# PEER expert gathers on the GpSimd queue: U-row fetches of one step interleaved with V-row fetches of the step before

A Trainium2 kernel in raw Bass, reviewed for correctness before it was run.

## The reference

~~~python
import jax, jax.numpy as jnp
from jax import lax
import numpy as np
D_MODEL = 1024
BATCH = 1
SEQ = 256
DEPTH = 2
GRID_W = 64
CTX_LEN = 256
N_MOD = 6
EPS = 1e-6
N_EVEN = (DEPTH + 1) // 2
N_ODD = DEPTH // 2
MLA_HEADS = 8
MLA_NOPE = 64
MLA_ROPE = 32
MLA_V = 64
MLA_Q_RANK = 256
MLA_KV_RANK = 128
MLA_SCALE = (MLA_NOPE + MLA_ROPE) ** -0.5
CONV_CH = 512
CONV_WIDTH = 31
AB_IN = MLA_Q_RANK + MLA_KV_RANK + MLA_ROPE + 2 * CONV_CH
AB_MIX = MLA_HEADS * MLA_V + CONV_CH
ROPE_BASE = 10000.0
Q_BLOCK = 128
HG_HEADS = 8
HG_DK = 128
HG_DV = D_MODEL // HG_HEADS
HG_F = HG_HEADS * HG_DK
HG_V = HG_HEADS * HG_DV
HG_IN = 3 * HG_F + 2 * HG_V
HG_CHUNK = 64
PEER_HEADS = 8
PEER_NKEYS = 128
PEER_EXPERTS = PEER_NKEYS * PEER_NKEYS
PEER_QDIM = 256
PEER_HALF = PEER_QDIM // 2
PEER_TOPK = 16
PEER_BLOCK = 128
kernel_name = 'hybrid_mla_conformer_hgrn2_peer_block'
def rms_norm(x, g):
    xf = x.astype(jnp.float32)
    y = xf * lax.rsqrt(jnp.mean(xf * xf, axis=-1, keepdims=True) + EPS)
    return (y * g.astype(jnp.float32)).astype(x.dtype)
def layer_norm(x, g, b):
    xf = x.astype(jnp.float32)
    mu = jnp.mean(xf, axis=-1, keepdims=True)
    xc = xf - mu
    y = xc * lax.rsqrt(jnp.mean(xc * xc, axis=-1, keepdims=True) + EPS)
    return (y * g.astype(jnp.float32) + b.astype(jnp.float32)).astype(x.dtype)
def modulate(h, shift, scale):
    return h * (1 + scale) + shift
def axial_rope_tables(n_tokens):
    rows = n_tokens // GRID_W
    row = jnp.repeat(jnp.arange(rows, dtype=jnp.float32), GRID_W)
    col = jnp.tile(jnp.arange(GRID_W, dtype=jnp.float32), rows)
    axis_dim = MLA_ROPE // 2
    inv = ROPE_BASE ** (-jnp.arange(0, axis_dim, 2, dtype=jnp.float32) / axis_dim)
    ang = jnp.concatenate([row[:, None] * inv, col[:, None] * inv], axis=-1)
    return jnp.cos(ang), jnp.sin(ang)
def apply_rope(x, cos, sin):
    xp = x.astype(jnp.float32).reshape(x.shape[:-1] + (x.shape[-1] // 2, 2))
    x0, x1 = xp[..., 0], xp[..., 1]
    out = jnp.stack([x0 * cos - x1 * sin, x0 * sin + x1 * cos], axis=-1)
    return out.reshape(x.shape).astype(x.dtype)
def mla_queries(cq, q_g, w_uq):
    B, T = cq.shape[:2]
    return (rms_norm(cq, q_g) @ w_uq).reshape(B, T, MLA_HEADS, MLA_NOPE + MLA_ROPE)
def mla_keys_values(ckv, k_rope, kv_g, w_ukv):
    B, T = ckv.shape[:2]
    kv = (rms_norm(ckv, kv_g) @ w_ukv).reshape(B, T, MLA_HEADS, MLA_NOPE + MLA_V)
    k = jnp.concatenate([kv[..., :MLA_NOPE], jnp.broadcast_to(k_rope[:, :, None, :], (B, T, MLA_HEADS, MLA_ROPE))], axis=-1)
    return k, kv[..., MLA_NOPE:]
def attend(q, k, v):
    s = jnp.einsum('bqhd,bkhd->bhqk', q, k).astype(jnp.float32) * MLA_SCALE
    p = jax.nn.softmax(s, axis=-1).astype(v.dtype)
    return jnp.einsum('bhqk,bkhd->bqhd', p, v)
def blocked_attention(q, k, v):
    B, T, H, dq = q.shape
    nb = T // Q_BLOCK
    qb = q.reshape(B, nb, Q_BLOCK, H, dq).transpose(1, 0, 2, 3, 4)
    ob = lax.map(lambda qi: attend(qi, k, v), qb)
    return ob.transpose(1, 0, 2, 3, 4).reshape(B, T, H, v.shape[-1])
def conformer_conv(u, conv_w, conv_b, ln_g, ln_b):
    a, gt = jnp.split(u, 2, axis=-1)
    y = a * jax.nn.sigmoid(gt)
    y = lax.conv_general_dilated(y, conv_w[:, None, :], window_strides=(1,),
                                 padding=[(CONV_WIDTH // 2, CONV_WIDTH // 2)],
                                 dimension_numbers=('NWC', 'WIO', 'NWC'),
                                 feature_group_count=CONV_CH) + conv_b
    return jax.nn.silu(layer_norm(y, ln_g, ln_b))
def mla_conv_mixer(h, hc, need_ctx_out, w_in, q_g, w_uq, kv_g, w_ukv, conv_w, conv_b, ln_g, ln_b, w_out):
    B, T = h.shape[:2]
    splits = [MLA_Q_RANK, MLA_Q_RANK + MLA_KV_RANK, MLA_Q_RANK + MLA_KV_RANK + MLA_ROPE]
    cq, ckv, kr, cu = jnp.split(h @ w_in, splits, axis=-1)
    cqc, ckvc, krc, cuc = jnp.split(hc @ w_in, splits, axis=-1)
    cos, sin = axial_rope_tables(T)
    q = mla_queries(cq, q_g, w_uq)
    q = jnp.concatenate([q[..., :MLA_NOPE], apply_rope(q[..., MLA_NOPE:], cos[:, None], sin[:, None])], axis=-1)
    k, v = mla_keys_values(ckv, apply_rope(kr, cos, sin), kv_g, w_ukv)
    kc, vc = mla_keys_values(ckvc, krc, kv_g, w_ukv)
    o = blocked_attention(q, jnp.concatenate([kc, k], axis=1), jnp.concatenate([vc, v], axis=1))
    y = jnp.concatenate([o.reshape(B, T, -1), conformer_conv(cu, conv_w, conv_b, ln_g, ln_b)], axis=-1) @ w_out
    if not need_ctx_out:
        return y, None
    oc = attend(mla_queries(cqc, q_g, w_uq), kc, vc)
    yc = jnp.concatenate([oc.reshape(B, hc.shape[1], -1), conformer_conv(cuc, conv_w, conv_b, ln_g, ln_b)], axis=-1) @ w_out
    return y, yc
def hgrn_lower_bounds(lb_param):
    p = jax.nn.softmax(lb_param.astype(jnp.float32), axis=0)
    cum = jnp.cumsum(p, axis=0)
    return cum - cum[0]
def gla_chunked(q, k, v, logf, s0):
    B, T, H, DK = q.shape
    DV = v.shape[-1]
    C = HG_CHUNK
    n = T // C
    q, k, v, logf = [a.reshape(B, n, C, H, a.shape[-1]) for a in (q, k, v, logf)]
    b = jnp.cumsum(logf, axis=2)
    b_last = b[:, :, -1:]
    q_in = q * jnp.exp(b)
    k_in = k * jnp.exp(-b)
    k_out = k * jnp.exp(b_last - b)
    mask = jnp.tril(jnp.ones((C, C), dtype=bool))
    a = jnp.where(mask, jnp.einsum('bnthk,bnshk->bnhts', q_in, k_in), 0.0)
    o_intra = jnp.einsum('bnhts,bnshv->bnthv', a, v)
    ds = jnp.einsum('bnshk,bnshv->bnhkv', k_out, v)
    decay = jnp.exp(b_last[:, :, 0])
    def step(s, inp):
        d, dsn = inp
        return d[..., None] * s + dsn, s
    s_final, s_prev = lax.scan(step, s0, (jnp.moveaxis(decay, 1, 0), jnp.moveaxis(ds, 1, 0)))
    s_prev = jnp.moveaxis(s_prev, 0, 1)
    o_inter = jnp.einsum('bnthk,bnhkv->bnthv', q_in, s_prev)
    return (o_intra + o_inter).reshape(B, T, H, DV), s_final
def hgrn_mixer(h, hc, layer_idx, need_ctx_out, w_in, lb_param, norm_g, w_out):
    lb = hgrn_lower_bounds(lb_param)[layer_idx]
    def heads(a, d):
        return a.reshape(a.shape[:2] + (HG_HEADS, d))
    def prep(hh):
        p = (hh @ w_in).astype(jnp.float32)
        q, zf, zb, i, g = jnp.split(p, [HG_F, 2 * HG_F, 3 * HG_F, 3 * HG_F + HG_V], axis=-1)
        ff = lb[0] + (1.0 - lb[0]) * jax.nn.sigmoid(zf)
        fb = lb[1] + (1.0 - lb[1]) * jax.nn.sigmoid(zb)
        fwd = (heads(jnp.log(ff), HG_DK), heads(1.0 - ff, HG_DK))
        bwd = (heads(jnp.log(fb), HG_DK), heads(1.0 - fb, HG_DK))
        return heads(q, HG_DK), heads(i, HG_DV), g, fwd, bwd
    def flip(a):
        return jnp.flip(a, axis=1)
    def readout(o, g, dtype):
        on = rms_norm(o, jnp.ones((HG_DV,), jnp.float32)).reshape(o.shape[:2] + (HG_V,))
        return ((on * norm_g * jax.nn.silu(g)).astype(dtype)) @ w_out
    B = h.shape[0]
    s0 = jnp.zeros((B, HG_HEADS, HG_DK, HG_DV), jnp.float32)
    qc, ic, gc, (lfc, kfc), (lbc, kbc) = prep(hc)
    oc_f, sc_f = gla_chunked(qc, kfc, ic, lfc, s0)
    oc_b, sc_b = gla_chunked(flip(qc), flip(kbc), flip(ic), flip(lbc), s0)
    q, i, g, (lf, kf), (lbk, kb) = prep(h)
    o_f, _ = gla_chunked(q, kf, i, lf, sc_f)
    o_b, _ = gla_chunked(flip(q), flip(kb), flip(i), flip(lbk), sc_b)
    y = readout(o_f + flip(o_b), g, h.dtype)
    if not need_ctx_out:
        return y, None
    return y, readout(oc_f + flip(oc_b), gc, hc.dtype)
def peer_ffn(h, w_q, sub_keys, u, v):
    shp = h.shape
    x = h.reshape(-1, shp[-1])
    n = x.shape[0]
    q = (x @ w_q).reshape(n, PEER_HEADS, 2, PEER_HALF)
    s = jnp.einsum('nhpd,hpkd->nhpk', q, sub_keys).astype(jnp.float32)
    sv, si = lax.top_k(s, PEER_TOPK)
    cand = (sv[:, :, 0, :, None] + sv[:, :, 1, None, :]).reshape(n, PEER_HEADS, PEER_TOPK * PEER_TOPK)
    cidx = (si[:, :, 0, :, None] * PEER_NKEYS + si[:, :, 1, None, :]).reshape(n, PEER_HEADS, PEER_TOPK * PEER_TOPK)
    top_s, pos = lax.top_k(cand, PEER_TOPK)
    eidx = jnp.take_along_axis(cidx, pos, axis=-1)
    gate = jax.nn.softmax(top_s, axis=-1).astype(x.dtype)
    nb = n // PEER_BLOCK
    def block(args):
        xb, eb, gb = args
        act = jax.nn.gelu(jnp.einsum('nd,nhkd->nhk', xb, u[eb]), approximate=False)
        return jnp.einsum('nhk,nhkd->nd', gb * act, v[eb])
    y = lax.map(block, (x.reshape(nb, PEER_BLOCK, shp[-1]),
                        eidx.reshape(nb, PEER_BLOCK, PEER_HEADS, PEER_TOPK),
                        gate.reshape(nb, PEER_BLOCK, PEER_HEADS, PEER_TOPK)))
    return y.reshape(shp)
def setup_inputs(seed: int = 0) -> dict:
    key = jax.random.key(seed)
    ks = iter(jax.random.split(key, 32))
    def nrm(shape, scale):
        return jax.random.normal(next(ks), shape, jnp.float32) * scale
    def gain(shape):
        return 1.0 + nrm(shape, 0.02)
    d = D_MODEL
    return {
        'x': nrm((BATCH, SEQ, d), 1.0),
        'c': nrm((BATCH, d), 1.0),
        'ctx': nrm((BATCH, CTX_LEN, d), 1.0),
        'c_ctx': nrm((d,), 1.0),
        'ada_w': nrm((DEPTH, d, N_MOD * d), 0.5 * d ** -0.5),
        'ada_b': nrm((DEPTH, N_MOD * d), 0.02),
        'norm1_g': gain((DEPTH, d)),
        'norm2_g': gain((DEPTH, d)),
        'ab_w_in': nrm((N_EVEN, d, AB_IN), d ** -0.5),
        'mla_q_norm_g': gain((N_EVEN, MLA_Q_RANK)),
        'mla_w_uq': nrm((N_EVEN, MLA_Q_RANK, MLA_HEADS * (MLA_NOPE + MLA_ROPE)), MLA_Q_RANK ** -0.5),
        'mla_kv_norm_g': gain((N_EVEN, MLA_KV_RANK)),
        'mla_w_ukv': nrm((N_EVEN, MLA_KV_RANK, MLA_HEADS * (MLA_NOPE + MLA_V)), MLA_KV_RANK ** -0.5),
        'conv_w': nrm((N_EVEN, CONV_WIDTH, CONV_CH), CONV_WIDTH ** -0.5),
        'conv_b': nrm((N_EVEN, CONV_CH), 0.02),
        'conv_ln_g': gain((N_EVEN, CONV_CH)),
        'conv_ln_b': nrm((N_EVEN, CONV_CH), 0.02),
        'ab_w_out': nrm((N_EVEN, AB_MIX, d), AB_MIX ** -0.5),
        'hg_w_in': nrm((N_ODD, d, HG_IN), d ** -0.5),
        'hg_lower_bound': nrm((DEPTH, 2, HG_F), 0.1),
        'hg_norm_g': gain((N_ODD, HG_V)),
        'hg_w_out': nrm((N_ODD, HG_V, d), HG_V ** -0.5),
        'peer_w_q': nrm((DEPTH, d, PEER_HEADS * PEER_QDIM), d ** -0.5),
        'peer_sub_keys': nrm((DEPTH, PEER_HEADS, 2, PEER_NKEYS, PEER_HALF), PEER_HALF ** -0.5),
        'peer_u': nrm((DEPTH, PEER_EXPERTS, d), d ** -0.5),
        'peer_v': nrm((DEPTH, PEER_EXPERTS, d), 0.25),
        'final_norm_g': gain((d,)),
    }
def reference(x, c, ctx, c_ctx, ada_w, ada_b, norm1_g, norm2_g, ab_w_in, mla_q_norm_g, mla_w_uq,
              mla_kv_norm_g, mla_w_ukv, conv_w, conv_b, conv_ln_g, conv_ln_b, ab_w_out, hg_w_in,
              hg_lower_bound, hg_norm_g, hg_w_out, peer_w_q, peer_sub_keys, peer_u, peer_v, final_norm_g):
    xc = ctx
    sc = jax.nn.silu(c)
    scc = jax.nn.silu(c_ctx)
    for l in range(DEPTH):
        need_ctx = l < DEPTH - 1
        mod = jnp.split((sc @ ada_w[l] + ada_b[l])[:, None, :], N_MOD, axis=-1)
        modc = jnp.split(scc @ ada_w[l] + ada_b[l], N_MOD, axis=-1)
        h = modulate(rms_norm(x, norm1_g[l]), mod[0], mod[1])
        hc = modulate(rms_norm(xc, norm1_g[l]), modc[0], modc[1])
        if l % 2 == 0:
            e = l // 2
            y, yc = mla_conv_mixer(h, hc, need_ctx, ab_w_in[e], mla_q_norm_g[e], mla_w_uq[e], mla_kv_norm_g[e],
                                   mla_w_ukv[e], conv_w[e], conv_b[e], conv_ln_g[e], conv_ln_b[e], ab_w_out[e])
        else:
            o = l // 2
            y, yc = hgrn_mixer(h, hc, l, need_ctx, hg_w_in[o], hg_lower_bound, hg_norm_g[o], hg_w_out[o])
        x = x + mod[2] * y
        h2 = modulate(rms_norm(x, norm2_g[l]), mod[3], mod[4])
        x = x + mod[5] * peer_ffn(h2, peer_w_q[l], peer_sub_keys[l], peer_u[l], peer_v[l])
        if need_ctx:
            xc = xc + modc[2] * yc
            hc2 = modulate(rms_norm(xc, norm2_g[l]), modc[3], modc[4])
            xc = xc + modc[5] * peer_ffn(hc2, peer_w_q[l], peer_sub_keys[l], peer_u[l], peer_v[l])
    return rms_norm(x, final_norm_g)
_drawn_inputs = setup_inputs
def setup_inputs(seed=0):
    import zlib
    import numpy as np
    out = dict(_drawn_inputs(seed))
    spreads = {}
    factors = {'ctx': 3.041,
     'norm1_g': 5.707,
     'norm2_g': 6.083,
     'mla_q_norm_g': 8.0,
     'mla_kv_norm_g': 8.0,
     'conv_b': 8.0,
     'conv_ln_g': 8.0,
     'conv_ln_b': 8.0,
     'hg_lower_bound': 3.781,
     'hg_norm_g': 8.0,
     'final_norm_g': 2.8}
    for name, (base, spread) in spreads.items():
        noise = np.random.default_rng([zlib.crc32(name.encode()), seed]).standard_normal(out[name].shape)
        drawn = base * np.exp(spread * noise) if base else spread * noise
        out[name] = __import__('jax').numpy.asarray(drawn.astype(out[name].dtype))
    for name, factor in factors.items():
        out[name] = (out[name] * factor).astype(out[name].dtype)
    return out
~~~

## The kernel before

This version passed the check below.

Parts that the change does not touch are left out, as marked.

~~~python
import concourse.bass as bass
from concourse import mybir
from contextlib import ExitStack
FP32 = mybir.dt.float32
U32 = mybir.dt.uint32
ALU = mybir.AluOpType
ACT = mybir.ActivationFunctionType
AX = mybir.AxisListType.X
P = 128
D = 1024
KT = D // P
T = 256
N2 = 2 * T
EPS = 1e-6
MOD_TILES = 6 * KT
HEADS = 8
NOPE, ROPE, VDIM = 64, 32, 64
QK = NOPE + ROPE
MLA_SCALE = QK ** -0.5
CONV_T = 4
TAPS = 31
HALO = TAPS // 2
CHUNK = 64
TOPK = 16
RING = 4
SLOTS = 8
NEG = -3.0e38
C_ID, C_MASK, C_IOTA, C_COS, C_SIN, C_END = 0, 128, 384, 400, 656, 912
# ... lines 29 to 44 left out
def build(nc, t, out):
    with ExitStack() as whole:
        def sem(name):
            return whole.enter_context(nc.semaphore(name))
        def sb(name, shape, dt=FP32, ctx=whole):
            return ctx.enter_context(nc.sbuf_tensor(name, shape, dt))
        def ps(name, shape, ctx):
            return ctx.enter_context(nc.psum_tensor(name, shape, FP32))
# ... lines 53 to 71 left out
        def load_tile(sp, name, i, j, g):
            if not (isinstance(g, int) and g < RING):
                sp.wait_ge(acc_ready, g - (RING - 1))
            src = t[name][i] if isinstance(i, int) else \
                t[name][bass.ds(i, 1), :, :].rearrange("a p n -> p (a n)")
            sp.dma_start(wring[:, j, :], src).then_inc(w_loaded[j], 16)
        def lin_loads(sp, which):
            name, n = lin[which]
            g0 = first[name]
            if n > RING:
                with sp.Fori(0, n // RING - 1) as it:
                    for j in range(RING):
                        load_tile(sp, name, it * RING + (RING + j), j, it * RING + (g0 + RING + j))
            if which + 1 < len(lin):
                for j in range(RING):
                    load_tile(sp, lin[which + 1][0], j, j, g0 + n + j)
        def lin_matmuls(pe, which, psum, rhs, n_cols, after=None):
            name, n = lin[which]
            g0 = first[name]
# ... lines 91 to 103 left out
            else:
                with pe.Fori(0, n // RING) as it:
                    trip(it)
        def lin_evac(eng, which, one):
            name, n = lin[which]
            g0 = first[name]
            with eng.Fori(0, n // RING) as it:
                for j in range(RING):
                    eng.wait_ge(acc_ready, it * RING + (g0 + j + 1))
                    one(it * RING + j, j).then_inc(acc_free, 1)
        def lin_done(eng, which, tiles=None):
            name, n = lin[which]
            eng.wait_ge(acc_free, RING + first[name] + (tiles or n))
# ... lines 117 to 119 left out
        GROUPS = 6 * D // 512
        FIRST = RING
# ... lines 122 to 135 left out
        def first_modulation(aw):
            with ExitStack() as c:
                rows = sb("rows", [P, FIRST, 512], ctx=c)
                pm = ps("pm", [P, FIRST, 512], c)
# ... lines 140 to 142 left out
                def _(sp):
# ... lines 144 to 156 left out
                    sp.wait_ge(s_xT, 16)
                @block.gpsimd
                def _(pool):
                    nc.gpsimd.memset(ones[:], 1.0)
                @block.scalar
                def _(act):
# ... lines 163 to 197 left out
        def norm_phase(tag, src, dst, cols, l, w):
            n = norms["done"]
            norms["done"] += 1
            with ExitStack() as c:
                sq = sb(f"{tag}_sqb", [P, KT, cols], ctx=c)
                rs = sb(f"{tag}_rsb", [P, cols], ctx=c)
                pn = ps(f"{tag}_pn", [P, 512], c)
                block = c.enter_context(nc.Block())
                def affine(eng, k):
                    for c2 in range(cols // T):
                        part = dst[:, k, c2 * T:(c2 + 1) * T]
                        if l is None:
                            a, b = vecs[:, V_FIN + k:V_FIN + k + 1], 0.0
                        else:
                            a, b = gainT[:, l, w, k, c2:c2 + 1], modT[:, l, 3 * w, k, c2:c2 + 1]
                        if eng is nc.scalar:
                            last = eng.activation(part, part, ACT.Identity, scale=a, bias=b)
                        elif l is None:
                            last = eng.tensor_scalar(part, part, a, None, ALU.mult)
                        else:
                            last = eng.tensor_scalar(part, part, a, b, ALU.mult, ALU.add)
# ... lines 219 to 248 left out
        def residual_evac(psum, cols, l, part):
            def one(i, j):
                for c2 in range(cols // T):
                    span = slice(c2 * T, (c2 + 1) * T)
                    last = nc.vector.scalar_tensor_tensor(
                        out=xT[:, bass.ds(i, 1), span], in0=psum[:, j:j + 1, span],
                        scalar=modT[:, l, part, bass.ds(i, 1), c2:c2 + 1].rearrange("p a c -> p (a c)"),
                        in1=xT[:, bass.ds(i, 1), span], op0=ALU.mult, op1=ALU.add)
                return last
            return one
        with ExitStack() as c0:
            mix = sb("mix", [P, KT, N2], ctx=c0)
            with ExitStack() as c1:
                cT = sb("cT", [P, 12, N2], ctx=c1)
                with ExitStack() as c:
                    hT = sb("hT0", [P, KT, N2], ctx=c)
                    aw = sb("aw", [P, RING, KT * 512], ctx=c)
# ... lines 266 to 275 left out
                    def _(sp):
                        lin_loads(sp, 0)
                    @block.gpsimd
                    def _(pool):
                        for n, g in enumerate(later):
                            if n >= RING:
                                pool.wait_ge(m_used, n - RING + 1)
                                pool.dma_start(aw[:, n % RING, :], t["ada_w"][g]).then_inc(m_loaded[n % RING], 16)
                    @block.vector
                    def _(dve):
                        for n in range(len(later)):
# ... lines 287 to 292 left out
                            for k in range(KT):
                                for x in range(2):
                                    w, to = aw[:, n % RING, k * 512:(k + 1) * 512], part[:, n % RING, x, :]
                                    if k == 0:
                                        ins = nc.vector.tensor_scalar(to, w, scT[:, k, x:x + 1], None, ALU.mult)
                                    else:
                                        dve.wait_ge(m_part, (n * KT + k - 1) * 2 + x + 1)
# ... lines 300 to 320 left out
                    def _(act):
                        lin_evac(act, 0, lambda i, j: nc.scalar.copy(cT[:, bass.ds(i, 1), :], pl[:, j:j + 1, :]))
                mla_phase(nc, t, sem, sb, ps, cT, mix, cst, vecs, ones, ident,
                          (V_QG, V_KVG, V_CB, V_LNG, V_LNB), scT, mod_finish)
            with ExitStack() as c:
                pl = ps("pl1", [P, RING, 512], c)
                block = c.enter_context(nc.Block())
# ... lines 328 to 336 left out
        cond.close()
        u_loaded = [sem(f"u_loaded{j}") for j in range(SLOTS)]
        v_loaded = [sem(f"v_loaded{j}") for j in range(SLOTS)]
        def peer_layer(l, cols):
            which = {0: 2, 1: 6}[l]
            peer_phase(nc, t, sem, sb, ps, xT, modT, cst, ident, l, cols, norm_phase, lin_loads, first[lin[which][0]],
                       w_loaded, wring, acc_ready, acc_free, which, u_loaded, v_loaded, l * HEADS * N2 // P)
        peer_layer(0, N2)
        hgrn_phase(nc, t, sem, sb, ps, xT, modT, cst, vecs, ones, ident, norm_phase, lin_loads,
                   lin_matmuls, lin_evac, lin_done, residual_evac, V_HGN)
        peer_layer(1, T)
        s_out = sem("s_out")
        with ExitStack() as c:
            yT = sb("yT", [P, KT, T], ctx=c)
            norm_phase("nf", xT, yT, T, None, None)
            block = c.enter_context(nc.Block())
            @block.sync
# ... lines 354 to 356 left out
def mla_phase(nc, t, sem, sb, ps, cT, mix, cst, vecs, ones, ident, cols, scT, mod_finish):
    V_QG, V_KVG, V_CB, V_LNG, V_LNB = cols
    rope_rows = slice(NOPE, QK)
    with ExitStack() as c:
        Q = sb("Q", [QK, HEADS, N2], ctx=c)
        K = sb("K", [QK, HEADS, N2], ctx=c)
        V = sb("V", [P, 4, HEADS * VDIM], ctx=c)
        gated = sb("gated", [P, CONV_T, 2, T + 2 * HALO], ctx=c)
        convw = sb("convw", [P, CONV_T, TAPS], ctx=c)
        GROUPS = 6 * D // 512
# ... lines 367 to 371 left out
        s_act, s_pe, s_dve, s_pool = sem("mla_act"), sem("mla_pe"), sem("mla_dve"), sem("mla_pool")
        s_q, s_qe, s_k, s_ke, s_v = (sem(f"mla_{x}") for x in ("q", "qe", "k", "ke", "v"))
        with ExitStack() as c2:
            wuq = sb("wuq", [P, 2, HEADS * P], ctx=c2)
# ... lines 376 to 379 left out
            QS = sb("QS", [QK, HEADS, T], ctx=c2)
            KS = sb("KS", [QK, N2], ctx=c2)
            KR = sb("KR", [QK, N2], ctx=c2)
# ... lines 383 to 387 left out
            def _(sp):
# ... lines 389 to 392 left out
                for j in range(2):
                    sp.dma_start(aw[:, j, :], t["ada_w"][GROUPS + j]).then_inc(m1_loaded[j], 16)
            @block.gpsimd
            def _(pool):
                nc.gpsimd.memset(rows[:], 0.0)
                nc.gpsimd.memset(gated[:], 0.0).then_inc(s_pool, 1)
            @block.scalar
            def _(act):
# ... lines 401 to 408 left out
                for m in range(4):
                    act.wait_ge(s_v, m + 1)
                    nc.scalar.copy(V[:, m, :], pq[:, (HEADS + m) % 3, :]).then_inc(s_qe, 1)
            @block.tensor
            def _(pe):
# ... lines 414 to 432 left out
                for m in range(4):
                    pe.wait_ge(s_qe, HEADS + m - 2)
                    nc.tensor.matmul(pq[:, (HEADS + m) % 3, :], lat[:, 2, m * P:(m + 1) * P], wuv[:],
                                     start=True, stop=True).then_inc(s_v, 1)
            @block.vector
            def _(dve):
# ... lines 439 to 468 left out
        O = sb("O", [P, 4, HEADS * VDIM], ctx=c)
        conv = sb("conv", [P, CONV_T, 2, T], ctx=c)
        with ExitStack() as c2:
            prob = sb("prob", [P, 2, N2], ctx=c2)
            probT = sb("probT", [P, 2, 4, P], ctx=c2)
# ... lines 474 to 576 left out
            def _(dve):
# ... lines 578 to 583 left out
                for u in range(len(units) + 2):
                    if u < len(units):
# ... lines 586 to 591 left out
                        nc.vector.tensor_scalar(nmx[:, u % 2:u % 2 + 1], nmx[:, u % 2:u % 2 + 1],
                                                -MLA_SCALE, None, ALU.mult).then_inc(at["nmx"], 1)
                    if u < TAPS:
                        for i in range(CONV_T):
# ... lines 596 to 603 left out
                    if u >= 2:
# ... lines 605 to 610 left out
                        nc.vector.tensor_scalar(O[:, m, h * VDIM:(h + 1) * VDIM], pO[:, v % 2, 0:VDIM],
                                                rden[:, v % 2:v % 2 + 1], None, ALU.mult).then_inc(at["norm"], 1)
                dve.wait_ge(m1_turned, GROUPS)
                mod_finish(Chain(dve, m1_done), 1, range(6), turned)
        with ExitStack() as c2:
            sq = sb("conv_sq", [P, CONV_T, N2], ctx=c2)
            rs = sb("conv_rs", [P, N2], ctx=c2)
# ... lines 618 to 662 left out
def peer_phase(nc, t, sem, sb, ps, xT, modT, cst, ident, l, cols, norm_phase, lin_loads, g0, w_loaded,
               wring, acc_ready, acc_free, which, u_loaded, v_loaded, steps_before):
    blocks = cols // P
    steps = blocks * HEADS
    TRIPS = HEADS // 2
    with ExitStack() as c:
        Y = sb(f"Y_{l}", [P, blocks, D], ctx=c)
        with ExitStack() as c2:
# ... lines 671 to 675 left out
            S = [sb(f"S{l}_{e}", [P, blocks, 2, P], ctx=c2) for e in range(2)]
            U = [sb(f"U{l}_{j}", [P, D], ctx=c2) for j in range(SLOTS)]
            Vr = [sb(f"V{l}_{j}", [P, D], ctx=c2) for j in range(SLOTS)]
            diag = sb(f"diag{l}", [P, TOPK, P], ctx=c2)
            junk = sb(f"junk{l}", [P, 2, D], ctx=c2)
# ... lines 681 to 691 left out
            e2 = sb(f"e2{l}", [P, 2, TOPK], ctx=c2)
            idx = [sb(f"idx{l}_{e}", [P, TOPK], U32, ctx=c2) for e in range(2)]
            mine = [sb(f"mine{l}_{e}", [P, TOPK], U32, ctx=c2) for e in range(2)]
            nmax = [sb(f"nmax{l}_{e}", [P, 1], ctx=c2) for e in range(2)]
            ex = [sb(f"ex{l}_{e}", [P, TOPK], ctx=c2) for e in range(2)]
# ... lines 697 to 706 left out
            s_keys, s_tr, s_tre, s_sc, s_sce, s_zero = (sem(f"p{l}_{x}") for x in ("keys", "tr", "tre", "sc", "sce", "zero"))
            s_idx, s_gelu, s_coef, s_diag, s_y, s_u, s_v, s_exp, s_ch, s_taken = (
                sem(f"p{l}_{x}") for x in ("idx", "gelu", "coef", "diag", "y", "ufree", "vfree", "exp", "chain", "taken"))
            TOPK_LINKS, STEP_LINKS = 24, 26
            block = c2.enter_context(nc.Block())
# ... lines 712 to 715 left out
            def trips(eng, body):
                with eng.Fori(0, TRIPS - 1) as p:
                    body(p, False)
                body(TRIPS - 1, True)
            def trip_steps(p, last):
                for hh in range(2):
                    for b in range(blocks):
                        yield p * (2 * blocks) + (hh * blocks + b), hh, b, last and hh == 1 and b == blocks - 1
            @block.sync
            def _(sp):
                sp.dma_start(keys[:], t[f"keys{l}"]).then_inc(s_keys, 16)
                lin_loads(sp, which)
            def pe_prepare(pe, part, p, n):
                if part == "scores":
                    pe.wait_ge(acc_free, p * RING + (RING + g0 + 2 * n + 2))
                    if not (isinstance(p, int) and p * 2 + n == 0):
                        pe.wait_ge(s_sce, p * 2 + n)
                    for b in range(blocks):
                        for i in range(2):
                            last = nc.tensor.matmul(psc[:, b, i, :], qT[:, i, b * P:(b + 1) * P],
                                                    keys[:, bass.ds(p * 4 + (2 * n + i), 1), :].rearrange("p a n -> p (a n)"),
                                                    start=True, stop=True)
                    last.then_inc(s_sc, 1)
                else:
                    i = ("q0", "q1").index(part)
                    j = 2 * n + i
                    pe.wait_ge(w_loaded[j % RING], p * 16 + (g0 // RING + j // RING + 1) * 16)
                    pe.wait_ge(acc_free, p * RING + (RING + g0 + j - 1))
                    for k in range(KT):
                        last = nc.tensor.matmul(pq[:, i, 0:cols], wring[:, j % RING, k * P:(k + 1) * P], hT[:, k, :],
                                                start=(k == 0), stop=(k == KT - 1))
                    last.then_inc(acc_ready, 1)
            def act_prepare(act, part, p, n):
                if part == "scores":
                    act.wait_ge(s_sc, p * 2 + (n + 1))
                    nc.scalar.copy(S[n % 2][:], psc[:]).then_inc(s_sce, 1)
                else:
                    i = ("q0", "q1").index(part)
                    act.wait_ge(acc_ready, p * RING + (g0 + 2 * n + i + 1))
                    nc.scalar.copy(qT[:, i, :], pq[:, i, 0:cols]).then_inc(acc_free, 1)
            def topk(chain, scores, e):
                v = nc.vector
                for h in range(2):
                    chain.apart(v.max(out=sv[:, h, 0:8], in_=scores[:, h]))
                    chain.apart(v.max_index(out=si[:, h, 0:8], in_max=sv[:, h, 0:8], in_values=scores[:, h]))
                    chain.apart(v.match_replace(out=rest[:, h], in_to_replace=sv[:, h, 0:8], in_values=scores[:, h], imm_value=NEG))
                    chain.apart(v.max(out=sv[:, h, 8:16], in_=rest[:, h]))
                    chain.apart(v.max_index(out=si[:, h, 8:16], in_max=sv[:, h, 8:16], in_values=rest[:, h]))
                chain.apart(v.tensor_tensor(cand[:], sv[:, 0, :].unsqueeze(2).broadcast_to([P, TOPK, TOPK]),
                                      sv[:, 1, :].unsqueeze(1).broadcast_to([P, TOPK, TOPK]), ALU.add))
                cf, cf2 = (x[:].rearrange("p a b -> p (a b)") for x in (cand, cand2))
                chain.apart(v.max(out=top[e][:, 0:8], in_=cf))
                chain.apart(v.max_index(out=pos[:, 0:8], in_max=top[e][:, 0:8], in_values=cf))
                chain.apart(v.match_replace(out=cf2, in_to_replace=top[e][:, 0:8], in_values=cf, imm_value=NEG))
                chain.apart(v.max(out=top[e][:, 8:16], in_=cf2))
                chain.apart(v.max_index(out=pos[:, 8:16], in_max=top[e][:, 8:16], in_values=cf2))
                chain(v.tensor_scalar(nmax[e][:], top[e][:, 0:1], -1.0, None, ALU.mult))
                chain(v.tensor_scalar(pij[:, 0], pos[:], 4, None, ALU.logical_shift_right))
                chain(v.tensor_scalar(pij[:, 1], pos[:], TOPK - 1, None, ALU.bitwise_and))
                chain(v.tensor_copy(pf[:], pij[:]))
                chain(v.tensor_copy(sif[:], si[:]))
                q4 = [P, 2, TOPK, TOPK]
                chain(v.tensor_tensor(hot[:], pf[:].unsqueeze(3).broadcast_to(q4),
                                      iota.unsqueeze(1).unsqueeze(1).broadcast_to(q4), ALU.is_equal))
                chain(v.tensor_tensor(hot[:], hot[:], sif[:].unsqueeze(2).broadcast_to(q4), ALU.mult))
                chain(v.tensor_reduce(e2[:], hot[:], AX, ALU.add))
                v.scalar_tensor_tensor(out=idx[e][:], in0=e2[:, 0], scalar=float(P), in1=e2[:, 1],
                                       op0=ALU.mult, op1=ALU.add).then_inc(s_idx, 1)
            def dots_of(dve, b, s):
                for k in range(TOPK):
                    j = k % SLOTS
                    dve.wait_ge(u_loaded[j], s * 32 + (steps_before * 32 + (k // SLOTS + 1) * 16))
                    dve.wait_ge(s_u, s * TOPK + (SLOTS + k - 1))
                    nc.vector.scalar_tensor_tensor(
                        out=junk[:, k % 2], in0=U[j][:], scalar=1.0, in1=H2[:, b, :],
                        op0=ALU.mult, op1=ALU.mult, accum_out=dots[:, k:k + 1]).then_inc(s_u, 1)
            @block.vector
            def _(dve):
                chain = Chain(dve, s_ch)
                dve.sem_inc(s_u, SLOTS)
                chain(nc.vector.memset(pY[:, 0:512], 0.0))
                chain(nc.vector.memset(pY[:, 512:D], 0.0))
                dve.sem_inc(s_y, 1)
                dve.wait_ge(s_sce, 1)
                topk(chain, S[0][:, 0], 0)
                assert chain.n == 2 + TOPK_LINKS, chain.n
                dve.wait_ge(s_zero, 1)
                dve.wait_ge(s_tre, 2 * blocks)
                def trip(p, last):
                    for s, hh, b, final in trip_steps(p, last):
                        e = b % 2
                        chain = Chain(dve, s_ch, s * STEP_LINKS + (2 + TOPK_LINKS))
                        if not final:
                            if b == blocks - 1:
                                wait_apart(dve, s_sce, p * 2 + (hh + 2))
                            wait_apart(dve, s_taken, s + 1)
                            topk(chain, S[(hh + (b + 1) // blocks) % 2][:, (b + 1) % blocks], 1 - e)
                        dots_of(dve, b, s)
                        dve.wait_ge(s_y, s + 1)
                        yb = Y[:, (b - 1) % blocks, :]
                        chain(nc.vector.tensor_tensor(yb, yb, pY[:], ALU.add))
                        dve.wait_ge(s_exp, s + 1)
                        chain(nc.vector.reciprocal(rden[:], den[e][:]))
                        assert final or chain.n == STEP_LINKS, chain.n
                        dve.wait_ge(s_gelu, s + 1)
                        nc.vector.scalar_tensor_tensor(out=coef[:], in0=act_t[:], scalar=rden[:, 0:1], in1=ex[e][:],
                                                       op0=ALU.mult, op1=ALU.mult).then_inc(s_coef, 1)
                trips(dve, trip)
                dve.wait_ge(s_y, steps + 1)
                nc.vector.tensor_tensor(Y[:, blocks - 1, :], Y[:, blocks - 1, :], pY[:], ALU.add)
            @block.gpsimd
            def _(pool):
                nc.gpsimd.memset(Y[:], 0.0).then_inc(s_zero, 1)
                pool.sem_inc(s_taken, 1)
                with pool.Fori(0, steps // 2) as p:
                    for e in range(2):
                        s = p * 2 + e
                        wait_apart(pool, s_idx, s + 1)
                        nc.gpsimd.tensor_copy(mine[e][:], idx[e][:]).then_inc(s_taken, 1)
                        wait_apart(pool, s_taken, s + 2)
                        for k in range(TOPK):
                            wait_apart(pool, s_u, s * TOPK + (k + 1))
                            nc.gpsimd.indirect_dma_start(
                                out=U[k % SLOTS][:], out_offset=None, in_=t[f"u{l}"],
                                in_offset=bass.IndirectOffsetOnAxis(ap=mine[e][:, k:k + 1], axis=0)
                            ).then_inc(u_loaded[k % SLOTS], 16)
                        for k in range(TOPK):
                            wait_apart(pool, s_v, s * TOPK + (k + 1))
                            nc.gpsimd.indirect_dma_start(
                                out=Vr[k % SLOTS][:], out_offset=None, in_=t[f"v{l}"],
                                in_offset=bass.IndirectOffsetOnAxis(ap=mine[e][:, k:k + 1], axis=0)
                            ).then_inc(v_loaded[k % SLOTS], 16)
            @block.scalar
            def _(act):
                def exponentials(s, e):
                    act.wait_ge(s_idx, s + 1)
                    nc.scalar.activation(ex[e][:], top[e][:], ACT.Exp, bias=nmax[e][:], accum_out=den[e][:]).then_inc(s_exp, 1)
                for part in ("q0", "q1", "scores"):
                    act_prepare(act, part, 0, 0)
                for n in range(2 * blocks):
                    act.wait_ge(s_tr, n + 1)
                    nc.scalar.copy(H2[:, n // 2, (n % 2) * 512:(n % 2 + 1) * 512], ptr[:, n % 2, :]).then_inc(s_tre, 1)
                exponentials(0, 0)
                def trip(p, last):
                    for s, hh, b, final in trip_steps(p, last):
                        if not final:
                            exponentials(s + 1, 1 - b % 2)
                        if not (last and hh == 1):
                            for part in beside[b]:
                                act_prepare(act, part, p, hh + 1)
                        act.wait_ge(s_u, s * TOPK + (TOPK + SLOTS))
                        nc.scalar.activation(act_t[:], dots[:], ACT.Gelu).then_inc(s_gelu, 1)
                        act.wait_ge(s_coef, s + 1)
                        for k in range(TOPK):
                            nc.scalar.activation(diag[:, k, :], ident, ACT.Copy, scale=coef[:, k:k + 1]).then_inc(s_diag, 1)
                trips(act, trip)
            @block.tensor
            def _(pe):
                pe.sem_inc(s_v, SLOTS)
                pe_prepare(pe, "q0", 0, 0)
                pe_prepare(pe, "q1", 0, 0)
                pe.wait_ge(s_keys, 16)
                pe_prepare(pe, "scores", 0, 0)
                for n in range(2 * blocks):
                    if n >= 2:
                        pe.wait_ge(s_tre, n - 1)
                    for k in range(4):
                        last = nc.tensor.transpose(ptr[:, n % 2, k * P:(k + 1) * P],
                                                   hT[:, 4 * (n % 2) + k, (n // 2) * P:(n // 2 + 1) * P], ident)
                    last.then_inc(s_tr, 1)
                def trip(p, last_trip):
                    for s, hh, b, final in trip_steps(p, last_trip):
                        if not (last_trip and hh == 1):
                            for part in beside[b]:
                                pe_prepare(pe, part, p, hh + 1)
                        for k in range(TOPK):
                            j = k % SLOTS
                            pe.wait_ge(s_diag, s * TOPK + (k + 1))
                            pe.wait_ge(v_loaded[j], s * 32 + (steps_before * 32 + (k // SLOTS + 1) * 16))
                            for half in range(2):
                                last = nc.tensor.matmul(pY[:, half * 512:(half + 1) * 512], diag[:, k, :],
                                                        Vr[j][:, half * 512:(half + 1) * 512],
                                                        start=(k == 0), stop=(k == TOPK - 1))
                            last.then_inc(s_v, 1)
                        pe.wait_ge(s_v, s * TOPK + (TOPK + SLOTS))
                        pe.sem_inc(s_y, 1)
                trips(pe, trip)
        with ExitStack() as c2:
            pt = ps(f"pt{l}", [P, 4, 512], c2)
            s_t, s_r = sem(f"p{l}_t"), sem(f"p{l}_r")
            block = c2.enter_context(nc.Block())
            @block.tensor
            def _(pe):
                for k in range(KT):
                    if k >= 4:
                        pe.wait_ge(s_r, k - 3)
                    for b in range(blocks):
                        last = nc.tensor.transpose(pt[:, k % 4, b * P:(b + 1) * P], Y[:, b, k * P:(k + 1) * P], ident)
                    last.then_inc(s_t, 1)
            @block.vector
            def _(dve):
                for k in range(KT):
                    dve.wait_ge(s_t, k + 1)
                    for c2_ in range(cols // T):
                        span = slice(c2_ * T, (c2_ + 1) * T)
                        last = nc.vector.scalar_tensor_tensor(out=xT[:, k, span], in0=pt[:, k % 4, span],
                                                              scalar=modT[:, l, 5, k, c2_:c2_ + 1], in1=xT[:, k, span],
                                                              op0=ALU.mult, op1=ALU.add)
                    last.then_inc(s_r, 1)
def hgrn_phase(nc, t, sem, sb, ps, xT, modT, cst, vecs, ones, ident, norm_phase, lin_loads, lin_matmuls,
               lin_evac, lin_done, residual_evac, V_HGN):
    CTX_CHUNKS = N2 // CHUNK // 2
    ORDER = ([4, 5, 6, 7, 0, 1, 2, 3], [7, 6, 5, 4, 3, 2, 1, 0])
    with ExitStack() as c:
        QG = sb("QG", [P, 2 * HEADS, T], ctx=c)
        OT = QG[:, 0:HEADS, :]
        with ExitStack() as c1:
            F = sb("F", [P, 2 * HEADS, N2], ctx=c1)
            KK = sb("KK", [P, 2 * HEADS, N2], ctx=c1)
            VI = sb("VI", [P, 4, D], ctx=c1)
            bs = sb("bs", [P, 2 * HEADS, N2], ctx=c1)
            kout = F
            two = range(2)
            halves = [slice(d * HEADS, (d + 1) * HEADS) for d in two]
            def flat(x, d):
                return x[:, halves[d], :].rearrange("p h n -> p (h n)")
            def chunks(x, d):
                return x[:, halves[d], :].rearrange("p h (c n) -> p (h c) n", n=CHUNK)
            def last_col(d):
                at = (CHUNK - 1) * (1 - d)
                return chunks(bs, d)[:, :, at:at + 1]
            with ExitStack() as c2:
                hT = sb("h1T", [P, KT, N2], ctx=c2)
                norm_phase("n1", xT, hT, N2, 1, 0)
                wi = sb("wi", [P, KT, 512], ctx=c2)
                starts = sb("starts", [P, N2], mybir.dt.bfloat16, ctx=c2)
                lb = sb("lb", [P, 2, 2 * KT], ctx=c2)
                mx = sb("lbmx", [P, 2 * KT], ctx=c2)
                low = sb("low", [P, 2 * KT], ctx=c2)
                room = sb("room", [P, 2 * KT], ctx=c2)
                pl = ps("plh", [P, RING, 512], c2)
                pi = ps("pi", [P, 2, 512], c2)
# ... lines 958 to 985 left out
                def _(act):
                    act.wait_ge(s_lb, 2)
                    nc.scalar.activation(lb[:], lb[:], ACT.Exp).then_inc(s_e, 1)
                    lin_evac(act, 3, lambda i, j: nc.scalar.activation(F[:, bass.ds(i, 1), :], pl[:, j:j + 1, :], ACT.Sigmoid))
                    for d in two:
                        act.wait_ge(s_lb, 8 + 2 * HEADS * (d + 1))
# ... lines 992 to 997 left out
                    values_evac(0)
                    lin_evac(act, 4, lambda i, j: nc.scalar.copy(QG[:, bass.ds(i, 1), :], pl[:, j:j + 1, 0:T]))
                    lin_done(act, 4)
                    nc.scalar.activation(QG[:, HEADS:], QG[:, HEADS:], ACT.Silu)
                    values_evac(1)
                @block.vector
                def _(dve):
# ... lines 1005 to 1022 left out
                    for d in two:
                        dve.wait_ge(s_ln, d + 1)
                        way = slice(None) if d == 0 else slice(None, None, -1)
                        for i in range(d * HEADS, (d + 1) * HEADS):
                            last = v.tensor_tensor_scan(bs[:, i, way], starts[:], F[:, i, way], 0.0, ALU.mult, ALU.add)
# ... lines 1028 to 1030 left out
            with ExitStack() as c2:
                AHEAD = 2
# ... lines 1033 to 1036 left out
                AM = [[sb(f"AM{e}{d}", [P, 2, P], ctx=c2) for d in two] for e in two]
                ST = [[sb(f"ST{e}{d}", [P, 7, P], ctx=c2) for d in two] for e in two]
# ... lines 1039 to 1043 left out
                block = c2.enter_context(nc.Block())
                @block.gpsimd
                def _(pool):
                    for e in two:
                        for d in two:
                            nc.gpsimd.memset(AM[e][d][:], 0.0).then_inc(s["zero"], 1)
                    for h in range(HEADS):
                        x = h % (1 + AHEAD)
                        pool.wait_ge(s["ex"], h + 1)
                        nc.gpsimd.tensor_tensor(kin[:, x], kin[:, x], KK[:, h::HEADS, 0:T], ALU.mult).then_inc(s["kin"], 1)
                @block.scalar
                def _(act):
# ... lines 1056 to 1171 left out
        with ExitStack() as c1:
            sq = sb("osq", [P, HEADS, T], ctx=c1)
            on = sb("on", [P, HEADS, T], ctx=c1)
            M = T // P
# ... lines 1176 to 1182 left out
            PAIRS = HEADS // 2
# ... lines 1184 to 1231 left out
def host_arrays(a):
    import numpy as np
    f = {k: np.asarray(v) for k, v in a.items()}
    def tiles(w):
        K, N = w.shape
# ... lines 1237 to 1241 left out
    o = {}
    o["xT"] = np.concatenate([f["x"][0], f["ctx"][0]], axis=0).T.reshape(KT, P, N2).transpose(1, 0, 2)
    o["cT"] = np.stack([f["c"][0], f["c_ctx"]], axis=1).reshape(KT, P, 2).transpose(1, 0, 2)
    o["ada_w"] = f["ada_w"].reshape(2, KT, P, 12, 512).transpose(0, 3, 2, 1, 4).reshape(24, P, KT * 512)
    o["ada_b"] = cols(f["ada_b"].reshape(-1))
    w = f["ab_w_in"][0]
    kr = w[:, 384:416]
    o["w_in"] = tiles(np.concatenate([w[:, :384], w[:, 320:384], kr, swapped(kr), w[:, 416:]], axis=1))
    wq = f["mla_w_uq"][0].reshape(256, HEADS, QK)
    rope = wq[:, :, NOPE:]
    wq = np.concatenate([wq, rope.reshape(256, HEADS, ROPE // 2, 2)[..., ::-1].reshape(256, HEADS, ROPE)], axis=2)
    o["w_uq"] = wq.reshape(2, P, HEADS * P).transpose(1, 0, 2)
    wkv = f["mla_w_ukv"][0].reshape(P, HEADS, NOPE + VDIM)
# ... lines 1255 to 1259 left out
    o["hg_zz"] = tiles(hg[:, 1024:3072])
    o["hg_qg"] = tiles(np.concatenate([hg[:, 0:1024], hg[:, 4096:5120]], axis=1))
    o["hg_i"] = hg[:, 3072:4096].reshape(KT, P, D).transpose(1, 0, 2)
    o["hg_out"] = tiles(f["hg_w_out"][0])
# ... lines 1264 to 1269 left out
    o["vecs"] = np.concatenate([cols(f[k].reshape(-1)) for k in (
        "norm1_g", "norm2_g", "final_norm_g", "mla_q_norm_g", "mla_kv_norm_g", "conv_b",
        "conv_ln_g", "conv_ln_b", "hg_norm_g")], axis=1)
    cst = np.zeros((P, C_END), np.float32)
    cst[:, C_ID:C_ID + P] = np.eye(P)
    s, q = np.arange(P)[:, None], np.arange(P)[None, :]
    same = s // CHUNK == q // CHUNK
    cst[:, C_MASK:C_MASK + P] = same & (s <= q)
# ... lines 1278 to 1280 left out
    inv = 10000.0 ** (-np.arange(0, ROPE // 2, 2, dtype=np.float64) / (ROPE // 2))
    ang = np.concatenate([(tok // 64)[:, None] * inv, (tok % 64)[:, None] * inv], axis=1).T
    cst[NOPE:QK, C_COS:C_COS + T] = np.repeat(np.cos(ang), 2, axis=0)
    sign = np.tile([-1.0, 1.0], ROPE // 2)[:, None]
    cst[NOPE:QK, C_SIN:C_SIN + T] = np.repeat(np.sin(ang), 2, axis=0) * sign
    o["consts"] = cst
    return {k: np.ascontiguousarray(v) for k, v in o.items()}
def kernel(**inputs):
    import numpy as np
    import concourse.bacc as bacc
    from concourse.bass_utils import run_bass_kernel_spmd
    arrays = host_arrays(inputs)
    nc = bacc.Bacc("TRN2", target_bir_lowering=False, num_devices=1)
    t = {k: nc.dram_tensor(k + "_dram", v.shape, mybir.dt.from_np(v.dtype), kind="ExternalInput").ap()
         for k, v in arrays.items()}
    out = nc.dram_tensor("out_dram", (P, KT, T), FP32, kind="ExternalOutput").ap()
# ... lines 1297 to 1301 left out
~~~

## The change

The GpSimd block used to issue all sixteen U gathers of a step and then all sixteen V gathers, so the next step's U rows queued behind V gathers that wait for the tensor engine. The new order pipelines by one step: step 0's U rows go first, then each trip takes the next indices and alternates a U fetch of step s with a V fetch of step s-1. An epilogue drains the last V rows. U rows should then arrive earlier, so the vector engine's dot products overlap the previous step's weighted sum.

~~~diff
--- before.py
+++ after.py
@@ -826,26 +826,40 @@
             @block.gpsimd
             def _(pool):
                 nc.gpsimd.memset(Y[:], 0.0).then_inc(s_zero, 1)
                 pool.sem_inc(s_taken, 1)
-                with pool.Fori(0, steps // 2) as p:
-                    for e in range(2):
-                        s = p * 2 + e
-                        wait_apart(pool, s_idx, s + 1)
-                        nc.gpsimd.tensor_copy(mine[e][:], idx[e][:]).then_inc(s_taken, 1)
-                        wait_apart(pool, s_taken, s + 2)
+                def take(s, e):
+                    wait_apart(pool, s_idx, s + 1)
+                    nc.gpsimd.tensor_copy(mine[e][:], idx[e][:]).then_inc(s_taken, 1)
+                    wait_apart(pool, s_taken, s + 2)
+                def fetch_u(s, e, k):
+                    wait_apart(pool, s_u, s * TOPK + (k + 1))
+                    nc.gpsimd.indirect_dma_start(
+                        out=U[k % SLOTS][:], out_offset=None, in_=t[f"u{l}"],
+                        in_offset=bass.IndirectOffsetOnAxis(ap=mine[e][:, k:k + 1], axis=0)
+                    ).then_inc(u_loaded[k % SLOTS], 16)
+                def fetch_v(s, e, k):
+                    wait_apart(pool, s_v, s * TOPK + (k + 1))
+                    nc.gpsimd.indirect_dma_start(
+                        out=Vr[k % SLOTS][:], out_offset=None, in_=t[f"v{l}"],
+                        in_offset=bass.IndirectOffsetOnAxis(ap=mine[e][:, k:k + 1], axis=0)
+                    ).then_inc(v_loaded[k % SLOTS], 16)
+                take(0, 0)
+                for k in range(TOPK):
+                    fetch_u(0, 0, k)
+                with pool.Fori(0, (steps - 2) // 2) as p:
+                    for e in (1, 0):
+                        s = p * 2 + (2 - e)
+                        take(s, e)
                         for k in range(TOPK):
-                            wait_apart(pool, s_u, s * TOPK + (k + 1))
-                            nc.gpsimd.indirect_dma_start(
-                                out=U[k % SLOTS][:], out_offset=None, in_=t[f"u{l}"],
-                                in_offset=bass.IndirectOffsetOnAxis(ap=mine[e][:, k:k + 1], axis=0)
-                            ).then_inc(u_loaded[k % SLOTS], 16)
-                        for k in range(TOPK):
-                            wait_apart(pool, s_v, s * TOPK + (k + 1))
-                            nc.gpsimd.indirect_dma_start(
-                                out=Vr[k % SLOTS][:], out_offset=None, in_=t[f"v{l}"],
-                                in_offset=bass.IndirectOffsetOnAxis(ap=mine[e][:, k:k + 1], axis=0)
-                            ).then_inc(v_loaded[k % SLOTS], 16)
+                            fetch_u(s, e, k)
+                            fetch_v(p * 2 + (1 - e), 1 - e, k)
+                take(steps - 1, 1)
+                for k in range(TOPK):
+                    fetch_u(steps - 1, 1, k)
+                    fetch_v(steps - 2, 0, k)
+                for k in range(TOPK):
+                    fetch_v(steps - 1, 1, k)
             @block.scalar
             def _(act):
                 def exponentials(s, e):
                     act.wait_ge(s_idx, s + 1)
~~~

## The check

The check is the build for the chip, then a run in the instruction-level simulator with its race detector on. The run must end, and the outputs must be finite and agree with the reference within bounds. The ways it can end:

A. it passes
B. a data race: two accesses to the same memory (SBUF, PSUM or DRAM) that nothing orders, a PSUM bank conflict among them
C. a semaphore race: a wait that different increments can meet, or an increment or clear that is not ordered with a wait and can change what the wait sees
D. deadlock or hang: instructions wait on each other for ever, whether the build finds the cycle, the simulator stops, or the run times out
E. NaN or inf turns up in an output or on the way
F. wrong values: finite, but they differ from the reference by more than the check allows
G. a read of memory that was never written or still holds another tile's data, or an access out of bounds
H. the build refuses the kernel: no space, an operand or instruction that the hardware rules do not allow, or a check of the builder such as low-precision accumulation
I. the chip stops the program with an error

## The review, before the run

**Trip coverage.** `steps` is 32 for layer 0 and 16 for layer 1.
- The loop `Fori(0, (steps - 2) // 2)` runs 15 or 7 trips, with `s = p * 2 + (2 - e)` covering 1 to steps-2.
- The prologue fetches U(0). The epilogue fetches U(steps-1), V(steps-2) and V(steps-1).
- Every U and V step appears once, and `e` equals s % 2 throughout. `fetch_v(p * 2 + (1 - e), 1 - e, k)` names step s-1 and its own `mine`. Safe.

**U and V slots.** The thresholds on `s_u` and `s_v` keep their form.
- U(s,k) waits `s * TOPK + (k + 1)`. With the initial 8, this means the dot that last read the slot is done.
- V is the same through `s_v`. Each `u_loaded[j]` and `v_loaded[j]` has at most one gather in flight. Safe.

**Deadlock.**
- U(s,8) waits for dot (s,0), so DVE must have finished step s-1, which needs `s_y` >= s. That needs V(s-2), fully issued in trip s-1.
- V(s-1,8) waits for matmul (s-1,0). That needs `coef` of s-1, which DVE produces before the dots of s.
- The risky link is DVE's `s_sce` wait at `b == blocks - 1`. If "scores" were prepared beside that same block, PE would need V(s-1,8..15), which now sit behind U(s,8).
- ACT runs `exponentials(s + 1, ...)` before its `act_prepare` parts, so that placement would already have hung the old version. Scores must be prepared in an earlier block, and the cycle does not close.
- `take(s)` needs topk(s), which DVE runs before dots(s-1). Safe.

**`idx` and `s_taken`.** topk(s+1) waits `s_taken` >= s+1, meaning take(s-1) has finished reading that `idx`. Unchanged.

**`mine[e]`, the least trusted place.** `take(s)` overwrites all 16 columns with `nc.gpsimd.tensor_copy(mine[e][:], idx[e][:])`. Earlier readers are the gathers of U(s-2) and V(s-2), through `ap=mine[e][:, k:k + 1]`.

Old order: before take(s), the queue had issued V(s-1,15), which waits `s_v` >= (s-1)*16+16. That implies PE had consumed eight rows of step s-1 and so every V row of step s-2. PE waits on `v_loaded` for each row, so all V(s-2) gathers had landed before `mine[e]` was rewritten.

New order: V(s-2) is issued in trip s-1, immediately before take(s).
- The last wait is `s_v` >= (s-2)*16+16. Less the initial 8, that proves matmuls (s-2,0..7) only.
- V(s-2,8..15) may still be in flight.
- take(s) waits only `s_idx` >= s+1. topk(s) runs at the start of DVE step s-1, when DVE knows through `s_y` only that PE finished step s-3.
- - `s_u` covers the U(s-2) gathers but says nothing about V(s-2,8..15).

With numbers, take(2) writes `mine[0]` after waiting `s_v` >= 16 and `s_idx` >= 3. V(0,8) to V(0,15) read columns 8..15 of `mine[0]`, and no semaphore shows any of them complete. V(0,15) is the instruction just ahead of the copy.

The pattern recurs at each reuse of either buffer, including `take(steps - 1, 1)` after V(steps-3). Each gather moves 128 rows of 4 KiB, so the short copy lands well inside its lifetime.

Pool program order is weak protection. The Trainium skill's GPSIMD Engine Reference says consecutive Pool instructions are no barrier between the eight Q7 cores, and that a pair of them builds the descriptors. Another core can rewrite its partitions of `mine` while those two still read offsets.

The remaining doubt is whether the detector charges the offset read to the gather's lifetime or to its issue on Pool.

A third `mine` buffer, or a wait for `s_v` >= (s-2)*16 + 24 before the copy, would restore the order.

**Numerics, shapes, build.** Operands and shapes of the gathers are unchanged, and expressions in `p` stay affine. No new SBUF or PSUM is taken.

Chances: A 27%, B 62%, C 1%, D 4%, E 1%, F 3%, G 1%, H 1%, I 0%.

Forecast: B

## The result

The version failed with a data race.

~~~text
RaceCondition: Single-core race (core 0)
WRITE(mine0_0) without proper synchronization with prior op READ(mine0_0) that updates v_loaded0 to 32, but this WRITE only waited on v_loaded0 >= 16.
Prior Instruction I-5847 :  PL DMACopy out=[dt.float32@V0_0_set:[[1024, 128], [1, 1024]]] in=[dt.float32@v0_dram_set:[[1024, 16384], [1, 1024]], dt.uint32@mine0_0_set+8:[[16, 128], [1, 1]], R[Pool_last_index_5845]] queue=qPoolDynamic mode=Copy oob_is_err=True cce_op=AluOpType.bypass single_packet=False ant_dge_precooked=False  update:S[v_loaded0]+=16
Current Instruction I-5948 :  PL TensorCopy wait:S[p0_idx]>=R[Pool_tmp_5712] out=[dt.uint32@mine0_0_set:[[16, 128], [1, 16]]] in=[dt.uint32@idx0_0_set:[[16, 128], [1, 16]]]  update:S[p0_taken]++1
~~~

## The repair

A later version passed the same check. Against the failing version:

~~~diff
--- before.py
+++ after.py
@@ -16,18 +16,19 @@
 HEADS = 8
 NOPE, ROPE, VDIM = 64, 32, 64
 QK = NOPE + ROPE
 MLA_SCALE = QK ** -0.5
 CONV_T = 4
 TAPS = 31
 HALO = TAPS // 2
 CHUNK = 64
 TOPK = 16
+MINE = 4
 RING = 4
 SLOTS = 8
 NEG = -3.0e38
 C_ID, C_MASK, C_IOTA, C_COS, C_SIN, C_END = 0, 128, 384, 400, 656, 912
 def wait_apart(eng, sem, value):
     if not isinstance(value, int):
         value = eng.to_reg(value)
         eng.wait_ge(sem, 1)
     eng.wait_ge(sem, value)
@@ -685,19 +686,19 @@
             cand = sb(f"cand{l}", [P, TOPK, TOPK], ctx=c2)
             cand2 = sb(f"cand2{l}", [P, TOPK, TOPK], ctx=c2)
             top = [sb(f"top{l}_{e}", [P, TOPK], ctx=c2) for e in range(2)]
             pos = sb(f"pos{l}", [P, TOPK], U32, ctx=c2)
             pij = sb(f"pij{l}", [P, 2, TOPK], U32, ctx=c2)
             pf = sb(f"pf{l}", [P, 2, TOPK], ctx=c2)
             hot = sb(f"hot{l}", [P, 2, TOPK, TOPK], ctx=c2)
             e2 = sb(f"e2{l}", [P, 2, TOPK], ctx=c2)
             idx = [sb(f"idx{l}_{e}", [P, TOPK], U32, ctx=c2) for e in range(2)]
-            mine = [sb(f"mine{l}_{e}", [P, TOPK], U32, ctx=c2) for e in range(2)]
+            mine = [sb(f"mine{l}_{e}", [P, TOPK], U32, ctx=c2) for e in range(MINE)]
             nmax = [sb(f"nmax{l}_{e}", [P, 1], ctx=c2) for e in range(2)]
             ex = [sb(f"ex{l}_{e}", [P, TOPK], ctx=c2) for e in range(2)]
             den = [sb(f"pden{l}_{e}", [P, 1], ctx=c2) for e in range(2)]
             rden = sb(f"prden{l}", [P, 1], ctx=c2)
             dots = sb(f"dots{l}", [P, TOPK], ctx=c2)
             act_t = sb(f"actt{l}", [P, TOPK], ctx=c2)
             coef = sb(f"coef{l}", [P, TOPK], ctx=c2)
             pY = ps(f"pY{l}", [P, D], c2)
             pq = ps(f"pq{l}", [P, 2, 512], c2)
@@ -823,48 +824,51 @@
                 trips(dve, trip)
                 dve.wait_ge(s_y, steps + 1)
                 nc.vector.tensor_tensor(Y[:, blocks - 1, :], Y[:, blocks - 1, :], pY[:], ALU.add)
             @block.gpsimd
             def _(pool):
                 nc.gpsimd.memset(Y[:], 0.0).then_inc(s_zero, 1)
                 pool.sem_inc(s_taken, 1)
                 def take(s, e):
                     wait_apart(pool, s_idx, s + 1)
-                    nc.gpsimd.tensor_copy(mine[e][:], idx[e][:]).then_inc(s_taken, 1)
+                    nc.gpsimd.tensor_copy(mine[e][:], idx[e % 2][:]).then_inc(s_taken, 1)
                     wait_apart(pool, s_taken, s + 2)
                 def fetch_u(s, e, k):
                     wait_apart(pool, s_u, s * TOPK + (k + 1))
                     nc.gpsimd.indirect_dma_start(
                         out=U[k % SLOTS][:], out_offset=None, in_=t[f"u{l}"],
                         in_offset=bass.IndirectOffsetOnAxis(ap=mine[e][:, k:k + 1], axis=0)
                     ).then_inc(u_loaded[k % SLOTS], 16)
                 def fetch_v(s, e, k):
                     wait_apart(pool, s_v, s * TOPK + (k + 1))
                     nc.gpsimd.indirect_dma_start(
                         out=Vr[k % SLOTS][:], out_offset=None, in_=t[f"v{l}"],
                         in_offset=bass.IndirectOffsetOnAxis(ap=mine[e][:, k:k + 1], axis=0)
                     ).then_inc(v_loaded[k % SLOTS], 16)
                 take(0, 0)
                 for k in range(TOPK):
                     fetch_u(0, 0, k)
-                with pool.Fori(0, (steps - 2) // 2) as p:
-                    for e in (1, 0):
-                        s = p * 2 + (2 - e)
-                        take(s, e)
+                def both(s, m):
+                    take(s, m)
+                    for k in range(TOPK):
+                        fetch_u(s, m, k)
+                        fetch_v(s - 1, (m - 1) % MINE, k)
+                with pool.Fori(0, (steps - 1) // MINE) as p:
+                    for i in range(MINE):
+                        s = p * MINE + (1 + i)
+                        take(s, (1 + i) % MINE)
                         for k in range(TOPK):
-                            fetch_u(s, e, k)
-                            fetch_v(p * 2 + (1 - e), 1 - e, k)
-                take(steps - 1, 1)
+                            fetch_u(s, (1 + i) % MINE, k)
+                            fetch_v(p * MINE + i, i, k)
+                for s in range((steps - 1) // MINE * MINE + 1, steps):
+                    both(s, s % MINE)
                 for k in range(TOPK):
-                    fetch_u(steps - 1, 1, k)
-                    fetch_v(steps - 2, 0, k)
-                for k in range(TOPK):
-                    fetch_v(steps - 1, 1, k)
+                    fetch_v(steps - 1, (steps - 1) % MINE, k)
             @block.scalar
             def _(act):
                 def exponentials(s, e):
                     act.wait_ge(s_idx, s + 1)
                     nc.scalar.activation(ex[e][:], top[e][:], ACT.Exp, bias=nmax[e][:], accum_out=den[e][:]).then_inc(s_exp, 1)
                 for part in ("q0", "q1", "scores"):
                     act_prepare(act, part, 0, 0)
                 for n in range(2 * blocks):
                     act.wait_ge(s_tr, n + 1)
~~~

## Which parts matter

Each of these was run through the same check:

- only the part of the repair at lines 25 to 25 (from `RING = 4`) of the failing version: failed with a data race, as before
- only the part of the repair at lines 832 to 832 (from `nc.gpsimd.tensor_copy(mine[e][:], idx[e][:]).then_inc(s_taken, 1)`) of the failing version: failed with a data race, as before
- the repair without its part at lines 694 to 694 (from `mine = [sb(f"mine{l}_{e}", [P, TOPK], U32, ctx=c2) for e in range(2)]`) of the failing version: was refused by the build ("IndexError: list index out of range /   line 343, in peer_layer: peer_phase(nc, t, sem, sb, ps, xT, modT, cst, ident, l, cols, norm_phase, lin_loads, first[lin[which][0]], /   line 827, in peer_phase: @block.gpsimd")
- the repair without its part at lines 832 to 832 (from `nc.gpsimd.tensor_copy(mine[e][:], idx[e][:]).then_inc(s_taken, 1)`) of the failing version: was refused by the build ("IndexError: list index out of range /   line 343, in peer_layer: peer_phase(nc, t, sem, sb, ps, xT, modT, cst, ident, l, cols, norm_phase, lin_loads, first[lin[which][0]], /   line 827, in peer_phase: @block.gpsimd")
- the repair without its part at lines 849 to 861 (from `with pool.Fori(0, (steps - 2) // 2) as p:`) of the failing version: failed with a data race, as before

## Why

**The fault.** Three lines of the failing version combine.
- `mine` has two buffers.
- `take` rewrites all of one with `nc.gpsimd.tensor_copy(mine[e][:], idx[e][:])`.
- The loop issues `fetch_v(p * 2 + (1 - e), 1 - e, k)`, the V gathers of step s-1, right before the next `take`, which reuses that same buffer.

**The message, counted out.** `mine0_0`, `V0_0` and `v0` place it in layer 0, where `steps_before` is 0. In step 0, slot 0 is loaded for k=0, taking `v_loaded0` to 16, and for k=8, taking it to 32. The prior instruction is therefore V(0,8). Its offset operand `mine0_0_set+8` is column 8, which agrees.

The write is the next copy into `mine[0]`, take(2). The order on Pool in the first loop trip is:
1. e=1, s=1: take(1, 1), then U(1,k) alternating with V(0,k).
2. e=0, s=2: take(2, 0).

V(0,k) waits for `s_v` >= k+1. The last, V(0,15), waits for 16. `s_v` starts at `SLOTS` = 8, so 16 proves matmuls (0,0) to (0,7). For slot 0 the tensor engine had then waited only for 16 on `v_loaded`, hence "only waited on v_loaded0 >= 16".

The copy's own wait, `s_idx` >= 3, adds nothing. topk(2) runs at the start of DVE step 1, and DVE had passed only `s_y` >= 1, the increment made after the memsets. V(0,8) to V(0,15) are thus all unconfirmed when their offsets are overwritten. The tool reports the first of them.

**Why the earlier version was ordered.** There, take(s) followed V(s-1,k). V(s-1,7) already waits for `s_v` >= (s-1)*16+8, which means every matmul of step s-2 is done and every V(s-2) gather has landed. The change removed that one step of distance.

**The repair.**
- `for e in range(MINE)` gives four buffers, and the new loop rotates through them.
- take(s) now overwrites the buffer last read by V(s-4).
- Before it, V(s-3,7) waited for `s_v` >= (s-3)*16+8, which proves every matmul of step s-4.
- The copy is ordered by a wait already in the code, so this is a cure and not a silencing.

**What the part runs decide.**
- The loop part is needed: without it the race returns, because the old loop uses only `mine[0]` and `mine[1]`.
- The extra buffers are needed: without them the build gives an IndexError.
- `idx[e % 2]` orders nothing. Alone it leaves the race, since e was only 0 or 1. It is needed because `idx` keeps two entries.
- `MINE = 4` alone leaves the race, since nothing in the failing version uses it.
- The `both` helper unrolls the remainder. 31 = 7*4 + 3 in layer 0 and 15 = 3*4 + 3 in layer 1 leave three steps each.

**Not settled.** By the same arithmetic three buffers would suffice, since V(s-2,7) proves all matmuls of step s-3. With two buffers, so would a wait for `s_v` >= (s-2)*16+24 before the copy for s >= 2. Neither was run. Four buffers keep the parity of `idx` fixed in a four-step unroll, where three buffers in a three-step unroll would not. One report is shown, so later races of the same pattern were not seen.

## On a chip

It could: a gather whose offsets are overwritten before its descriptors are built would fetch the expert rows of step s instead of step s-2, giving wrong values with no error. The Trainium skill's GPSIMD Engine Reference says that consecutive Pool instructions do not hold the Q7 cores back against each other and that a pair of cores builds the descriptors, so program order alone does not protect the offsets. Nothing shown measures how often this would happen, and the gathers most exposed are the last ones before the copy.

## The review in hindsight

The forecast was right, and the review named the pair of instructions that the tool reported. The deciding step was "Less the initial 8, that proves matmuls (s-2,0..7) only", followed by the case of take(2) against V(0,8) to V(0,15).

The doubt it left open was whether the detector charges the offset read to the gather's lifetime or to its issue. The message answers that: the read is held until `v_loaded0` reaches 32, the gather's completion.

One sentence claimed too much: "so the short copy lands well inside its lifetime". Nothing shown times the copy against the gathers, and fourteen more gathers, each behind its own wait, stand between V(0,8) and the copy. The argument did not need it, because the missing order is enough for a race.

Of its two proposed fixes, the third buffer is a smaller form of the repair that passed. Neither was run.

## What to carry to other kernels

When queue order changes so that a consumer is issued one step later, recount the lifetime of every small operand it reads, index tables included, and not only of the large buffers it fills. Treat a gather's offset table as in use until the gather's completion semaphore is known to have arrived. Work out what the last wait before the overwrite proves, subtracting any initial credit: here a credit of 8 on `s_v` left eight of sixteen gathers unconfirmed. Adding buffers helps only if the loop rotates through them, as the part runs show.
